# A change to a kernel

A Trainium2 kernel in Tile for eight cores. Each change is traced through the code before it is run; then its result is given, and at the end why.

## The inputs

From the reference program:

~~~python
D_MODEL = 1024
BATCH = 1
SEQ = 2048
DEPTH = 1
CHUNK = 64
N_HEADS_TOTAL = 16
HEAD_DIM = D_MODEL // N_HEADS_TOTAL
N_HEADS_A = 4
LEFT_CHUNKS = 8
BAND = (LEFT_CHUNKS + 1) * CHUNK
MAX_REL = 128
N_HEADS_B = 4
Q_BLOCK = 128
N_HEADS_C = 8
DECAY_LORA = D_MODEL // 16
AAA_LORA = D_MODEL // 16
GATE_LORA = D_MODEL // 8
WIDTH_A = N_HEADS_A * HEAD_DIM
WIDTH_B = N_HEADS_B * HEAD_DIM
WIDTH_C = N_HEADS_C * HEAD_DIM
MIX_WIDTH = WIDTH_A + WIDTH_B + WIDTH_C
COLS_A = 3 * WIDTH_A
COLS_B = 3 * WIDTH_B + N_HEADS_B
COLS_C = 3 * WIDTH_C + DECAY_LORA + AAA_LORA + GATE_LORA
IN_COLS = COLS_A + COLS_B + COLS_C
C_SPLITS = [int(s) for s in np.cumsum([WIDTH_C, WIDTH_C, WIDTH_C, DECAY_LORA, AAA_LORA])]
D_FF = ((8 * D_MODEL // 3 + 127) // 128) * 128
CONV_W = 3
RMS_EPS = 1e-6
LNX_EPS = 64e-5
NEG_INF = -1e30
kernel_name = "hybrid_chunked_fox_rwkv7_convglu"
_drawn_inputs = setup_float32
def setup_float32(seed: int = 0) -> dict:
    key = jax.random.key(0)
    ks = iter(jax.random.split(key, 32))
    nrm = lambda shape, s: jax.random.normal(next(ks), shape, jnp.float32) * s
    L = DEPTH
    return {
        "x": jax.random.normal(next(ks), (BATCH, SEQ, D_MODEL), jnp.float32),
        "mix_norm_g": 1.0 + nrm((L, D_MODEL), 0.02),
        "w_in": nrm((L, D_MODEL, IN_COLS), D_MODEL ** -0.5),
        "q_norm_a": 1.0 + nrm((L, HEAD_DIM), 0.02),
        "k_norm_a": 1.0 + nrm((L, HEAD_DIM), 0.02),
        "rel_bias": nrm((L, N_HEADS_A, 2 * MAX_REL + 1), 0.5),
        "q_norm_b": 1.0 + nrm((L, HEAD_DIM), 0.02),
        "k_norm_b": 1.0 + nrm((L, HEAD_DIM), 0.02),
        "forget_bias": 3.0 + nrm((L, N_HEADS_B), 0.5),
        "shift_mu": jax.random.uniform(next(ks), (L, COLS_C), jnp.float32),
        "w0": -2.0 + nrm((L, WIDTH_C), 0.5),
        "w2": nrm((L, DECAY_LORA, WIDTH_C), 0.5 * DECAY_LORA ** -0.5),
        "a0": nrm((L, WIDTH_C), 0.1),
        "a2": nrm((L, AAA_LORA, WIDTH_C), AAA_LORA ** -0.5),
        "g2": nrm((L, GATE_LORA, WIDTH_C), GATE_LORA ** -0.5),
        "k_k": 0.85 + nrm((L, N_HEADS_C, HEAD_DIM), 0.05),
        "k_a": 1.0 + nrm((L, N_HEADS_C, HEAD_DIM), 0.05),
        "r_k": nrm((L, N_HEADS_C, HEAD_DIM), 0.1),
        "lnx_g": 1.0 + nrm((L, WIDTH_C), 0.02),
        "lnx_b": nrm((L, WIDTH_C), 0.02),
        "w_out": nrm((L, MIX_WIDTH, D_MODEL), MIX_WIDTH ** -0.5),
        "ffn_norm_g": 1.0 + nrm((L, D_MODEL), 0.02),
        "w_up": nrm((L, D_MODEL, 2 * D_FF), D_MODEL ** -0.5),
        "conv_w": nrm((L, CONV_W, D_FF), CONV_W ** -0.5),
        "conv_b": nrm((L, D_FF), 0.02),
        "w_down": nrm((L, D_FF, D_MODEL), D_FF ** -0.5),
    }
def setup_float32(seed=0):
    import zlib
    import numpy as np
    out = dict(_drawn_inputs(seed))
    spreads = {}
    factors = {'mix_norm_g': 3.333,
     'q_norm_a': 8.0,
     'k_norm_a': 8.0,
     'rel_bias': 3.243,
     'q_norm_b': 8.0,
     'k_norm_b': 8.0,
     'w2': 2.832,
     'a0': 3.545,
     'k_k': 7.831,
     'lnx_g': 8.0,
     'lnx_b': 7.6,
     'ffn_norm_g': 3.843,
     'conv_b': 5.876}
    for name, (base, spread) in spreads.items():
        noise = np.random.default_rng([zlib.crc32(name.encode()), seed]).standard_normal(out[name].shape)
        drawn = base * np.exp(spread * noise) if base else spread * noise
        out[name] = __import__('jax').numpy.asarray(drawn.astype(out[name].dtype))
    for name, factor in factors.items():
        out[name] = (out[name] * factor).astype(out[name].dtype)
    return out
def setup_inputs():
    return {k: jnp.asarray(v).astype(jnp.bfloat16) for k, v in setup_float32(0).items()}
~~~

## The kernel

This version passes the check below. Parts that the changes do not touch are left out, as marked.

~~~python
from concourse import mybir
import concourse.bass as bass
from concourse.masks import make_identity
AF = mybir.ActivationFunctionType
OP = mybir.AluOpType
AX = mybir.AxisListType
bf = mybir.dt.bfloat16
f32 = mybir.dt.float32
NEG = -1e30
GROUPS = [list(range(8))]
EIGHT = ("core_a", "core_b", "hbm")
FOUR = ("core_a", "core_b")
# ... lines 13 to 27 left out
def kernel(tc, ins, outs):
# ... lines 29 to 49 left out
    def pst(tag=None, dt=f32):
        if tag is None:
            tag = "rsorsors"[turn[0] % 8]
            turn[0] += 1
        return ps.tile([128, 512 if dt == f32 else 1024], dt, tag=tag, name="pst" + tag, bufs=TAGB[tag])
# ... lines 55 to 66 left out
    kr = at(54592, [128, 1025], bf, "kr")
# ... lines 68 to 70 left out
    rr = at(R2 + 16384, [128, 1025], bf, "rr")
# ... lines 72 to 102 left out
    pool_region = contextlib.ExitStack()
    pool_region.enter_context(tc.manual_schedule(engines={POOL}))
# ... lines 105 to 127 left out
    rows = cst.tile([128, 3, 64], bf, name="rows")
# ... lines 129 to 153 left out
    nc.gpsimd.memset(blk[0:64, 0:64], 1.0)
    nc.gpsimd.memset(blk[64:128, 64:128], 1.0)
    vf = cst.tile([128, 115], f32, name="vf")
    vo = cst.tile([128, 16], f32, name="vo")
    rkv = cst.tile([128, 2], bf, name="rkv")
    nc.vector.memset(rkv[:], 0.0)
    def fold(W, act=False):
        for kt in range(8):
            if act:
                nc.scalar.activation(W[:, kt, :], W[:, kt, :], AF.Copy, scale=vf[:, kt:kt + 1])
            else:
                nc.vector.tensor_scalar(W[:, kt, :], W[:, kt, :], vf[:, kt:kt + 1], None, op0=OP.mult)
    rTs = [cst.tile([128, 4], f32, name=f"rT{i}") for i in range(4)]
    for t_ in (rr, kr):
        nc.vector.memset(t_[:, 0:1], 0.0)
    nc.vector.memset(rinv[:, 0:1], 1.0)
    kA = at(RX, [128, T], bf, "kA")
    kB = at(RX + 4096, [128, T], bf, "kB")
    qA = at(RX + 8192, [128, DC], bf, "qA")
    qB = at(RX + 10240, [128, DC], bf, "qB")
    vAB = at(RX + 12288, [128, 16, 2, 65], bf, "vAB")
    gls = at(RX + 16448, [128, T], bf, "gls")
    yAB = at(RX + 20544, [128, 8, 128], bf, "yAB")
    XO, PO, DO = RX + 22592, RX + 26688, RX + 29760
    vt = at(RX + 30592, [128, 16, 64], bf, "vt")
    rs = at(RX + 32640, [128, 1024], bf, "rs")
    ks = at(RX + 34688, [128, 1024], bf, "ks")
    rk = at(RX + 36736, [128, 1024], bf, "rk")
    was = at(RD + 14336, [128, T], bf, "was")
    fz = cst.tile([128, 16], f32, name="fz")
    xres = cst.tile([128, 8, 258], bf, name="xres")
    def proj(out, W, c0, rhs_of):
        for kt in range(8):
            mm(out, W[:, kt, c0:c0 + 128], rhs_of(kt), start=(kt == 0), stop=(kt == 7))
# ... lines 188 to 199 stand in the diff
    def rinv_of(tb, pp):
        c0 = 512 * tb
        nc.scalar.activation(rinv[:, 1 + c0:513 + c0], pp[:], AF.Ln, scale=1.0 / 1024, bias=epsb[:, 1:2])
        nc.scalar.activation(rinv[:, 1 + c0:513 + c0], rinv[:, 1 + c0:513 + c0], AF.Exp, scale=-0.5)
    def epsm_of(tb, pp):
        nc.vector.tensor_scalar(epsm[:, 512 * tb:512 * tb + 512], pp[:], 1e-6 / 1024, 1e-12, op0=OP.mult, op1=OP.add)
    def rT_of(tb):
        c0 = 512 * tb
        pr = pst("o")
        for j in range(4):
            mm(pr[:, j:j + 1], rinv[0:1, 1 + c0 + 128 * j:129 + c0 + 128 * j], onef[0:1, 0:1], start=(j == 0), stop=(j == 3))
        nc.vector.tensor_copy(rTs[tb][:], pr[:, 0:4])
    def values(tt):
        pv = pst("s")
        for kt in range(8):
            mm(pv[:, 0:193], xT[:, kt, 16 + 128 * tt:144 + 128 * tt], Wv[:, kt, :], start=(kt == 0), stop=(kt == 7))
        sc = rTs[tt // 4][:, tt % 4:tt % 4 + 1]
        nc.scalar.activation(vt[:, tt, :], pv[:, 0:64], AF.Copy, scale=sc)
        nc.scalar.activation(vAB[:, tt, :, 0:64], pv[:, 64:192].rearrange("p (a b) -> p a b", b=64), AF.Copy, scale=sc)
        nc.scalar.activation(fz[:, tt:tt + 1], pv[:, 192:193], AF.Copy, scale=sc)
    def squares(h, dve):
        xq = at(R2, [128, 8, 1024], bf, "xq")
        for kt in range(8):
            xs = xT[:, kt, 16 + 1024 * h:1040 + 1024 * h]
            if kt in dve:
                nc.vector.tensor_tensor(xq[:, kt, :], xs, xs, op=OP.mult)
            else:
                nc.scalar.activation(xq[:, kt, :], xs, AF.Square)
        return xq
    def ss_mm(pp, xq, kt, i):
        mm(pp[:], ones[:], xq[:, kt, 512 * i:512 * i + 512], start=(kt == 0), stop=(kt == 7))
    def rk_mm(pp, kt, tb):
        mm(pp[:], Wrk[:, kt, :], xT[:, kt, 16 + 512 * tb:528 + 512 * tb], start=(kt == 0), stop=(kt == 7))
    def lora_mm():
        pw = [pst("s"), pst("s")]
        for i in range(2):
            proj(pw[i][:, 0:257], Wl, 128 * i, lambda kt: xT[:, kt, bass.ds(pid * 256 + 15, 257)])
        return pw
    def lora(pw):
        ro = rinv[:, bass.ds(pid * 256, 257)]
        for i in range(2):
            nc.vector.tensor_tensor(lown[:, i, :], pw[i][:, 0:257], ro, op=OP.mult)
            nc.vector.tensor_scalar(lsh[:, i, :], lown[:, i, 1:257], vo[:, 7 + i:8 + i], None, op0=OP.mult)
            nc.vector.scalar_tensor_tensor(lsh[:, i, :], lown[:, i, 0:256], vf[:, 15 + i:16 + i], lsh[:, i, :], op0=OP.mult, op1=OP.add)
            if i == 0:
                nc.scalar.activation(lsh[0:64, 0, :], lsh[0:64, 0, :], AF.Tanh)
            else:
                nc.scalar.activation(lsh[:, 1, :], lsh[:, 1, :], AF.Sigmoid)
    def share():
        dst = [t_[:].rearrange("p (r c) -> p r c", r=8) for t_ in (was, gls)]
        with tc.collective(replica_groups=GROUPS, shared_outs=dst, sems=2) as cc:
            n_ = [cc.remote_dma_broadcast_einops(dst[i], lsh[:, i, :], remote_sem=cc.sems[i], repeat="R p c -> S p R c") for i in range(2)]
            for i in range(2):
                cc.wait_inc(cc.sems[i], n_[i], acquire=[dst[i]])
# ... lines 254 to 261 stand in the diff
            mm(pa_[64 * hf:64 * hf + 64, :], w2s[64:128, :], was[64:128, cc0:cc0 + 512])
        nc.scalar.activation(ld[:, 4 * q:4 * q + 4, 1:129], pz[:].rearrange("p (a b) -> p a b", b=128), AF.Sigmoid, bias=vf[:, 10:11])
        nc.scalar.activation(av[:, 4 * q:4 * q + 4, :], pa_[:].rearrange("p (a b) -> p a b", b=128), AF.Sigmoid, bias=vf[:, 11:12])
    def norm_sq(pp):
        sq = at(R2 + 36864, [128, 512], bf, "sq", bufs=2)
        nc.scalar.activation(sq[:], pp[:], AF.Square)
        return sq
    def norm_mm(sq, eps_ap, tag):
        p2 = pst(tag)
        mm(p2[:], blk[:], sq[:], start=True, stop=False)
        if len(eps_ap.shape) == 4:
            eps_ap = eps_ap.rearrange("p i o t -> p i (o t)")
            mm(p2[:].rearrange("p (i t) -> p i t", t=128), blk[:], eps_ap, start=False, stop=True)
        else:
            mm(p2[:], blk[:], eps_ap, start=False, stop=True)
        return p2
    def norm_fa(p2):
        fa = at(R2 + 32768, [128, 512], f32, "fa", bufs=2)
        nc.scalar.activation(fa[:], p2[:], AF.Ln, scale=1.0 / 64)
        nc.scalar.activation(fa[:], fa[:], AF.Exp, scale=-0.5)
        return fa
    def norm_out(pp, fa, gcol, dstA, dstB):
        nc.vector.scalar_tensor_tensor(dstA, pp[0:64, :], vf[0:64, gcol:gcol + 1], fa[0:64, :], op0=OP.mult, op1=OP.mult)
        nc.vector.scalar_tensor_tensor(dstB, pp[64:128, :], vf[64:128, gcol:gcol + 1], fa[64:128, :], op0=OP.mult, op1=OP.mult)
    def k_mm(tb, tag="r"):
        pk = pst(tag)
        proj(pk[:], Wk, 0, lambda kt: xT[:, kt, 16 + 512 * tb:528 + 512 * tb])
        return pk
    def k_eps(tb):
        return epsm[:, 512 * tb:512 * tb + 512]
    def q_eps(j):
        return epsm[:].rearrange("p (i two t) -> p i two t", two=2, t=128)[:, 4 * j:4 * j + 4, bass.ds(par, 1), :]
    def k_out(tb, pk, fa):
        norm_out(pk, fa, 17, kA[0:64, 512 * tb:512 * tb + 512], kB[0:64, 512 * tb:512 * tb + 512])
    def q_mm(j, tag):
        pq = pst(tag)
        own = xT[:, :, 16:16 + T].rearrange("p k (i two t) -> p k i two t", two=2, t=128)
        for kt in range(8):
            mm(pq[:].rearrange("p (i t) -> p i t", t=128), Wq[:, kt, :],
               own[:, kt, 4 * j:4 * j + 4, bass.ds(par, 1), :].rearrange("p i o t -> p i (o t)"), start=(kt == 0), stop=(kt == 7))
        return pq
    def q_out(j, pq, fa):
        norm_out(pq, fa, 18, qA[0:64, 512 * j:512 * j + 512], qB[0:64, 512 * j:512 * j + 512])
# ... lines 305 to 323 left out
    def vmix(q):
        sl = slice(8 * q, 8 * q + 8)
        nc.gpsimd.tensor_tensor(vs1[:, sl, :], vt[:, sl, :], omr[:].unsqueeze(1).to_broadcast([128, 8, 64]), op=OP.mult)
        nc.gpsimd.tensor_tensor(vs2[:, sl, :], vt[:, sl, :], rows[:, 0:1, :].to_broadcast([128, 8, 64]), op=OP.mult)
# ... lines 328 to 345 left out
    def prep_decay(q):
        cs = slice(4 * q, 4 * q + 4)
        nc.vector.tensor_tensor_scan(cl[:, cs].rearrange("p a b -> p (a b)"), m0[:].rearrange("p a b -> p (a b)"),
                                     ld[:, cs].rearrange("p a b -> p (a b)"), 0.0, op0=OP.mult, op1=OP.add)
        nc.vector.tensor_copy(cm[:, cs], cl[:, cs, 64])
        nc.vector.tensor_tensor(cl[:, cs], cl[:, cs], cm[:, cs].unsqueeze(2).to_broadcast([128, 4, 129]), op=OP.subtract)
# ... lines 352 to 355 left out
    def prep_k2(q):
        f = slice(512 * q, 512 * q + 512)
        avf = av[:, 4 * q:4 * q + 4].rearrange("p a b -> p (a b)")
        nc.gpsimd.tensor_scalar(k2[:, f], avf, vf[:, 13:14], vo[:, 5:6], op0=OP.mult, op1=OP.add)
        nc.gpsimd.tensor_tensor(k2[:, f], k2[:, f], ks[:, f], op=OP.mult)
    def prep(q):
        cs = slice(4 * q, 4 * q + 4)
        f = slice(512 * q, 512 * q + 512)
        rn = rns[q]
        avf = av[:, cs].rearrange("p a b -> p (a b)")
        nc.vector.scalar_tensor_tensor(kq[:, f], kq[:, f], float(2.0 ** 10), rn[:], op0=OP.mult, op1=OP.mult)
        nc.vector.tensor_tensor(ksq[:, f], kq[:, f], avf, op=OP.mult)
        nc.vector.tensor_tensor(Bt[:, cs], v4(ksq, q), Pi[:, cs], op=OP.mult)
        nc.vector.tensor_tensor(AR[:, cs, 0, :], v4(kq, q), P[:, cs, 0:128], op=OP.mult)
        nc.vector.tensor_tensor(AR[:, cs, 1, :], v4(rs, q), P[:, cs, 1:129], op=OP.mult)
        nc.vector.tensor_tensor(Kt[:, cs], v4(k2, q), Pi[:, cs], op=OP.mult)
    def prep_late(q):
# ... lines 373 to 377 left out
        nc.gpsimd.tensor_tensor(rk[:, f], rs[:, f], k2[:, f], op=OP.mult)
# ... lines 379 to 387 left out
    ss = [pst("r"), pst("r")]
    prk = [pst("s"), pst("s")]
    for kt in range(8):
        for i in range(2):
            ss_mm(ss[i], xq, kt, i)
        for i in range(2):
            rk_mm(prk[i], kt, i)
    pk = [None] * 4
    rinv_of(0, ss[0])
    epsm_of(0, ss[0])
    rinv_of(1, ss[1])
    epsm_of(1, ss[1])
# ... lines 400 to 407 left out
    pk[0] = k_mm(0)
    evac_rk(0, prk[0])
    rT_of(0)
    pk[1] = k_mm(1)
    evac_rk(1, prk[1])
    rT_of(1)
    fa0 = norm_mm(norm_sq(pk[0]), k_eps(0), "r")
    xq = squares(1, (0, 2, 4, 6, 7))
    values(0)
    values(1)
    fa1 = norm_mm(norm_sq(pk[1]), k_eps(1), "r")
    k_out(0, pk[0], norm_fa(fa0))
    values(2)
    k_out(1, pk[1], norm_fa(fa1))
    values(3)
# ... lines 423 to 431 left out
    gd(out=rows[:, 0, :], in_=mu_d[bass.ds(pid * 64 + 1024, 64)].partition_broadcast(128))
    gd(out=fb[:], in_=ins["forget_bias"][0].partition_broadcast(128))
    gd(out=rows[:, 1, :], in_=ins["lnx_g"][0].partition_broadcast(128))
    gd(out=rows[:, 2, :], in_=ins["lnx_b"][0].partition_broadcast(128))
# ... lines 436 to 456 left out
    identf = cst.tile([128, 128], f32, name="identf")
    make_identity(nc, identf[:])
    level_masks((4, 8, 16))
    flip = cst.tile([128, 128], bf, name="flip")
    nc.gpsimd.memset(flip[:], 0.0)
    nc.gpsimd.affine_select(out=flip[:], in_=flip[:], compare_op=OP.not_equal, fill=1.0, base=-127, pattern=[[1, 128]], channel_multiplier=1)
    cwide = cst.tile([128, 384], bf, name="cwide")
    nc.gpsimd.memset(cwide[:], 0.0)
    nc.gpsimd.affine_select(out=cwide[:], in_=cwide[:], compare_op=OP.is_ge, fill=NEG, base=128, pattern=[[-1, 384]], channel_multiplier=1)
    maskB = cst.tile([128, 256], bf, name="maskB")
    nc.gpsimd.tensor_copy(maskB[:], cwide[:, bass.ds(par * (-128) + 128, 256)])
    nc.gpsimd.tensor_copy(fbf[:], fb[:])
    nc.gpsimd.tensor_scalar(omr[:], rows[:, 0, :], -1.0, 1.0, op0=OP.mult, op1=OP.add)
    nc.gpsimd.tensor_copy(tabr[:, 0:511], tabr[:, 511:512].to_broadcast([1, 511]))
    gd(out=ext[:], in_=tabr[:])
    bandr = cst.tile([128, 640], bf, name="bandr")
    e0 = ext[:]
    nc.gpsimd.dma_start(out=bandr[:], in_=bass.AP(e0.tensor, e0.offset, [[1, 128], [1, 640]]))
    band = cst.tile([128, 640], bf, name="band")
    biasA = cst.tile([128, 768], bf, name="biasA")
    def bias_a():
        nc.gpsimd.memset(biasA[:], NEG)
        for c0, c1 in ((0, 512), (512, 640)):
            pf = pst("s")
            mm(pf[:, 0:c1 - c0], flip[:], bandr[:, c0:c1])
            nc.scalar.activation(band[:, c0:c1], pf[:, 0:c1 - c0], AF.Copy)
        nc.gpsimd.memset(band[0:64, 576:640], NEG)
        nc.gpsimd.memset(band[64:128, 0:64], NEG)
        nc.gpsimd.tensor_copy(biasA[:, bass.ds(par * 128, 640)], band[:])
    fold(Wl)
    fold(Wq)
    ss = [pst("r"), pst("r")]
    for kt in range(8):
        for i in range(2):
# ... lines 491 to 496 stand in the diff
    share()
    prk = [pst("r"), pst("r")]
    for i in range(2):
        for kt in range(8):
            rk_mm(prk[i], kt, 2 + i)
    for i in range(2):
# ... lines 503 to 539 stand in the diff
    Kt2 = at(RD + 24704, [128, 8, 128], bf, "Kt2")
    def scales():
        nc.vector.tensor_tensor(Dl[:, 0:7], cl[:, 0:7, 128], cm[:, 1:8], op=OP.add)
        nc.vector.memset(Dl[:, 7:8], 0.0)
        cmx = cst.tile([64, 1], f32, name="cmx")
        nc.vector.tensor_copy(cmx[:], cm[64:128, 0:1])
        nc.vector.tensor_tensor(Dl[0:64, 7:8], cl[0:64, 7, 128:129], cmx[:], op=OP.add)
    def scales_exp():
        nc.scalar.activation(Dl[:], Dl[:], AF.Exp, scale=E5)
    def scales_copy():
        nc.vector.tensor_copy(D[:, 0:8], Dl[0:64, :])
        nc.vector.tensor_copy(D[:, 8:16], Dl[64:128, :])
    Atok = at(RD + 12416, [128, 16, 2, 64], bf, "Atok")
    Bneg = at(RD + 16512, [128, 16, 64], bf, "Bneg")
    Ktok = at(RD + 18560, [128, 16, 64], bf, "Ktok")
    Hh = at(RD + 20608, [64, 16, 64], bf, "Hh")
    Rh = at(RD + 22656, [64, 16, 128], bf, "Rh")
    LM = at(R2, [128, 16, 4, 128], bf, "LM")
    TT = at(R2 + 16384, [128, 16, 128], bf, "TT")
    TN = at(R2 + 20480, [128, 16, 128], bf, "TN")
    AU = at(R2 + 24576, [128, 16, 2, 64], bf, "AU")
    Gt = at(R2 + 41088, [64, 16, 64], bf, "Gt")
    Na = at(R2 + 43136, [64, 8, 64], bf, "Na")
    dD = at(RX + 30592, [64, 16, 64], bf, "dD")
    Gc = at(RX + 32640, [64, 8, 64], bf, "Gc")
    Hc = at(RX + 33664, [64, 8, 64], bf, "Hc")
    b4 = lambda m_: m_[:].unsqueeze(1).to_broadcast([128, 4, 128])
    p4 = lambda p_: p_[:].rearrange("p (a b) -> p a b", b=128)
    qof = lambda grp: (grp % 2, grp // 2)
    def tok(q, k_):
        src, dst, sgn = ((lambda c_: AR[:, c_, 0, :], Atok[:, :, 0, :], 1.0), (lambda c_: Bt2[:, c_, :], Bneg[:], -1.0),
                         (lambda c_: Kt2[:, c_, :], Ktok[:], 1.0))[k_]
        pb = pst("r", bf)
        for i in range(4):
            nc.tensor.transpose(pb[:, 128 * i:128 * i + 128], src(4 * q + i), ident[:])
        pv4 = pb[:, 0:512].rearrange("p (c h k) -> p h c k", h=2, k=64)
        for hf in range(2):
            nc.scalar.activation(dst[:, 8 * hf + 4 * q:8 * hf + 4 * q + 4], pv4[:, hf], AF.Copy, scale=sgn)
    def lm_mm(grp):
        cs = [4 * grp + i for i in range(4)]
        sl = slice(4 * grp, 4 * grp + 4)
        for j in cs:
            hs = slice(64 * (j // 8), 64 * (j // 8) + 64)
            c_ = j % 8
            pl = pst("r")
            ar = AR[hs, c_, :, :].rearrange("p a b -> p (a b)")
            mm(pl[:, 0:256], Bt[hs, c_, :], ar)
            mm(pl[:, 256:512], Kt[hs, c_, :], ar)
            lmj = LM[:, j].rearrange("p a b -> p (a b)")
            if j % 2 == 0:
                nc.vector.tensor_tensor(lmj, pl[:], lmask[:].rearrange("p a b -> p (a b)"), op=OP.mult)
            else:
                nc.scalar.activation(lmj[:, 0:256], pl[:, 0:256], AF.Copy, scale=-1.0)
                nc.scalar.activation(lmj[:, 256:512], pl[:, 256:512], AF.Copy)
                l4 = lmj.rearrange("p (a b t) -> p a b t", b=2, t=128)
                nc.gpsimd.affine_select(out=l4, in_=l4, compare_op=OP.is_ge, fill=0.0, base=-1, pattern=[[0, 2], [1, 2], [1, 128]], channel_multiplier=-1)
    def lm_fin(grp):
        cs = [4 * grp + i for i in range(4)]
        sl = slice(4 * grp, 4 * grp + 4)
        sel = nc.gpsimd.affine_select(out=LM[:, sl, 0, :], in_=LM[:, sl, 0, :], compare_op=OP.not_equal, fill=1.0, base=0, pattern=[[0, 4], [1, 128]],
                                channel_multiplier=-1)
        nc.vector.tensor_tensor(TT[:, sl], LM[:, sl, 0, :], b4(m2T), op=OP.mult)
        pb = pst("r", bf)
        for i, j in enumerate(cs):
            nc.tensor.transpose(pb[:, 128 * i:128 * i + 128], TT[:, j, :], ident[:])
        nc.scalar.activation(TN[:, sl].rearrange("p a b -> p (a b)"), pb[:, 0:512], AF.Copy)
        return sel
# ... lines 607 to 636 left out
    def fin1(grp):
        cs = [4 * grp + i for i in range(4)]
        sl = slice(4 * grp, 4 * grp + 4)
        pa_ = pst("r")
        for i, j in enumerate(cs):
            mm(pa_[:, 128 * i:128 * i + 128], TT[:, j, :], Atok[:, j].rearrange("p a b -> p (a b)"))
        nc.scalar.activation(AU[:, sl].rearrange("p a b c -> p a (b c)"), p4(pa_), AF.Copy)
    def fin2(grp):
        cs = [4 * grp + i for i in range(4)]
        sl = slice(4 * grp, 4 * grp + 4)
        pg = pst("r")
        for i, j in enumerate(cs):
            mm(pg[0:64, 64 * i:64 * i + 64], AU[:, j, 0, :], Bneg[:, j, :])
        for i, j in enumerate(cs):
            mm(pg[0:64, 256 + 64 * i:320 + 64 * i], Bneg[:, j, :], AU[:, j, 1, :], start=True, stop=False)
            mm(pg[0:64, 256 + 64 * i:320 + 64 * i], Ktok[:, j, :], Vc[:, j, :], start=False, stop=True)
        pN = pst("r")
        for p in range(2):
            j = cs[2 * p]
            mm(pN[0:64, 64 * p:64 * p + 64], Bneg[:, j, :], AU[:, j, 0, :])
        f_ = lambda t_: t_.rearrange("p a b -> p (a b)")
        nc.vector.tensor_tensor(f_(Gt[:, sl]), pg[0:64, 0:256], f_(dD[:, sl]), op=OP.add)
        nc.scalar.activation(f_(Hh[:, sl]), pg[0:64, 256:512], AF.Copy)
        nc.vector.tensor_tensor(Na[:, 2 * grp:2 * grp + 2], pN[0:64, 0:128].rearrange("p (a b) -> p a b", b=64),
                                dD[:, sl].rearrange("p (a two) b -> p a two b", two=2)[:, :, 0, :], op=OP.add)
    def pair(grp):
        pc = pst("r")
        for p in range(2):
            j = 4 * grp + 2 * p
            mm(pc[0:64, 64 * p:64 * p + 64], Na[:, 2 * grp + p, :], Gt[:, j + 1, :])
        for p in range(2):
            j = 4 * grp + 2 * p
            mm(pc[0:64, 128 + 64 * p:192 + 64 * p], Gt[:, j + 1, :], Hh[:, j, :])
        nc.scalar.activation(Gc[:, 2 * grp:2 * grp + 2].rearrange("p a b -> p (a b)"), pc[0:64, 0:128], AF.Copy)
        nc.vector.tensor_tensor(Hc[:, 2 * grp:2 * grp + 2], pc[0:64, 128:256].rearrange("p (a b) -> p a b", b=64),
                                Hh[:, 4 * grp:4 * grp + 4].rearrange("p (a two) b -> p a two b", two=2)[:, :, 1, :], op=OP.add)
# ... lines 673 to 705 left out
    def forget_d():
        for i in range(3):
            ch = cst.tile([16, 128], bf, name=f"ch{i}")
            nc.vector.tensor_copy(ch[:], cr[:])
            if i < 2:
                nc.vector.tensor_tensor(cr[:], cr[:], ch[:], op=OP.subtract)
            last_row = nc.gpsimd.dma_start(out=kB[65 + i:66 + i, :].rearrange("o (a b) -> o a b", b=128), in_=ch[:])
        return last_row
# ... lines 714 to 724 left out
    r16 = lambda i_: rows[:, i_:i_ + 1, :].to_broadcast([128, 16, 64])
# ... lines 726 to 740 left out
    def out_norm(q):
        qs = slice(8 * q, 8 * q + 8)
        y_ = pys[q][:].rearrange("p (a b) -> p a b", b=64)
        nc.scalar.activation(ysq[:, qs, :], y_, AF.Square)
        nc.vector.reduce_sum(s2[:, qs], ysq[:, qs, :], axis=AX.X)
        nc.scalar.activation(s2[:, qs], s2[:, qs], AF.Ln, scale=1.0 / 64, bias=epsb[:, 0:1])
        nc.scalar.activation(s2[:, qs], s2[:, qs], AF.Exp, scale=-0.5)
    def out_gate(q):
        qs = slice(8 * q, 8 * q + 8)
        y_ = pys[q][:].rearrange("p (a b) -> p a b", b=64)
        b_ = yb[:, qs, :]
        nc.vector.tensor_tensor(b_, y_, s2[:, qs].unsqueeze(2).to_broadcast([128, 8, 64]), op=OP.mult)
        nc.vector.tensor_tensor(b_, b_, GG[:, qs, :], op=OP.mult)
        nc.vector.tensor_tensor(ypad[:, qs, bass.ds(par * 64, 64)], b_, BB[:, qs, :], op=OP.add)
    def out_send(q):
        pb = pst("r", bf)
        for i in range(8):
            nc.tensor.transpose(pb[:, 128 * i:128 * i + 128], ypad[:, 8 * q + i, :], ident[:])
        nc.scalar.activation(sendC[:, 4 * q:4 * q + 4, 2:258], pb[:].rearrange("p (a b) -> p a b", b=256), AF.Copy)
    odd = lambda t_, q: t_[:, 8 * q:8 * q + 8, :].rearrange("p (a two) b -> p a two b", two=2)
    pys = [None, None]
    def inner(q):
        pys[q] = pst("r")
        for i in range(8):
            j = 8 * q + i
            o = pys[q][:, 64 * i:64 * i + 64]
            mm(o, LM[:, j, 1, :], AU[:, j, 1, :], start=(i == 0), stop=False)
            mm(o, LM[:, j, 3, :], Vc[:, j, :], start=False, stop=False)
    def state(m):
        pS = pst("r")
        mm(pS[0:64, 0:64], Gc[:, m, :], Sp[:, 2 * m, :])
        nc.vector.tensor_tensor(Sp[:, 2 * m + 2, :], pS[0:64, 0:64], Hc[:, m, :], op=OP.add)
    def outer(q):
        pO = pst("r")
        for i in range(4):
            mm(pO[0:64, 64 * i:64 * i + 64], Gt[:, 8 * q + 2 * i, :], Sp[:, 8 * q + 2 * i, :])
        nc.vector.tensor_tensor(odd(Sp, q)[:, :, 1, :], pO[0:64, 0:256].rearrange("p (a b) -> p a b", b=64), odd(Hh, q)[:, :, 0, :], op=OP.add)
    def finish(q):
        for i in range(8):
            j = 8 * q + i
# ... lines 781 to 787 stand in the diff
            if k_ + 1 < len(steps):
                Xn = level_x(*steps[k_ + 1])
            level_u(n, g_, Xk, k_ % 2 == 1)
            yield
            if 8 <= k_ < 14:
                tok((k_ - 8) // 3, (k_ - 8) % 3)
            if k_ in (14, 15):
                gate_mm(k_ - 14)
            if k_ == 16:
                bonus()
            if 17 <= k_ < 21:
# ... lines 799 to 814 stand in the diff
        pair(3)
        state(1)
        fin3(1)
        yield
        state(2)
        inner(0)
        yield
        state(3)
        outer(0)
        yield
        fin3(2)
        state(4)
        yield
        finish(0)
        state(5)
        yield
        out_norm(0)
        fin3(3)
        yield
        state(6)
        yield
        out_gate(0)
        inner(1)
        yield
        outer(1)
        yield
        finish(1)
        yield
        out_norm(1)
        out_send(0)
        yield
        yield
        out_gate(1)
        yield
        yield
        out_send(1)
        nc.vector.tensor_copy(sendC[:, 1:8, 0:2], sendC[:, 0:7, 256:258])
        with tc.collective(replica_groups=GROUPS, shared_outs=[recvC[:]], sems=1) as cc:
            (rv,) = cc.sems
            n_ = cc.remote_dma_broadcast_einops(recvC[:], sendC[:], remote_sem=rv, rearrange="R p S c -> S p R c")
            cc.wait_inc(rv, n_, acquire=[recvC[:]])
        yield
    seq = (4, 8, 16, 32, 64, 128)
    def rn_exp(q):
# ... lines 859 to 911 stand in the diff
        mx = at(DO, [128, 4], f32, "mx", bufs=4)
        mb = at(DO + 128, [128, 1], bf, "mb", bufs=4)
        for b_ in range(nbank):
            bl = blocks[4 * b_:4 * b_ + 4]
            w_ = 128 * len(bl)
            pS = pst("s")
            ms = [x_ for x_ in range(len(bl)) if 4 * b_ + x_ >= m_from]
            mm(pS[:, 0:w_], q_t[:, 128 * i:128 * i + 128], k_t[:, 128 * bl[0]:128 * bl[0] + w_], start=True, stop=not ms)
            if ms:
                mo = (4 * b_ + ms[0] - m_from) * 128
                mm(pS[:, 128 * ms[0]:w_], ident[:], m_ap[:, mo:mo + w_ - 128 * ms[0]], start=False, stop=True)
            nc.vector.reduce_max(mb[:] if nbank == 1 else mx[:, b_:b_ + 1], pS[:, 0:w_], axis=AX.X)
            if b_ == nbank - 1 and nbank > 1:
                nc.vector.reduce_max(mb[:], mx[:, 0:nbank], axis=AX.X)
            yield mb
    def max_row(i, q_t, mb):
        po = pst("o")
        mm(po[0:1, 128:256], mb[:], ident[:])
        nc.vector.tensor_copy(q_t[64:65, 128 * i:128 * i + 128], po[0:1, 128:256])
        return po
    def pass2(po, i, q_t, k_t, v_t, blocks, m_ap, m_from, ycol):
        nb = len(blocks)
        nbank = (nb + 3) // 4
        held = None
        def weigh(b_, bl, pT):
            for x_, kb in enumerate(bl):
                mm(po[:, 0:65], pT[:, 128 * x_:128 * x_ + 128], vAB[:, kb, v_t, :], start=(b_ == 0 and x_ == 0),
                   stop=(b_ == nbank - 1 and x_ == len(bl) - 1))
        for b_ in range(nbank):
            bl = blocks[4 * b_:4 * b_ + 4]
            w_ = 128 * len(bl)
            pS = pst("s")
            for x_, kb in enumerate(bl):
                o = pS[:, 128 * x_:128 * x_ + 128]
                g_ = 4 * b_ + x_
                mm(o, k_t[:, 128 * kb:128 * kb + 128], q_t[:, 128 * i:128 * i + 128], start=True, stop=g_ < m_from)
                if g_ >= m_from:
                    mm(o, m_ap[:, 128 * (g_ - m_from):128 * (g_ - m_from) + 128], ident[:], start=False, stop=True)
            pT = at(PO, [128, 512], bf, "pT", bufs=3)
            nc.scalar.activation(pT[:, 0:w_], pS[:, 0:w_], AF.Exp)
            if held:
                weigh(*held)
            held = (b_, bl, pT)
            yield
        weigh(*held)
        rc = at(DO + 320, [128, 1], f32, "rc", bufs=2)
        nc.vector.reciprocal(rc[:], po[:, 64:65])
        nc.vector.tensor_scalar(yAB[:, i, ycol:ycol + 64], po[:, 0:64], rc[:, 0:1], None, op0=OP.mult)
        yield
    jobs = []
    for i in range(8):
        ab = list(range(max(0, 2 * i - 4), 2 * i + 2))
        mA = biasA[:, 128 * (6 - len(ab)):768]
        jobs.append(((i, qA, kA, ab, mA, 0), (i, qA, kA, 0, ab, mA, 0, 0)))
# ... lines 966 to 972 stand in the diff
            a_ = pass1(*jobs[t_][0]) if t_ < 16 else iter(())
            c_ = pass2(pos[t_ - 2], *jobs[t_ - 2][1]) if t_ >= 2 else iter(())
            first = True
            go_a = go_c = True
            while go_a or go_c:
                r_ = next(a_, None)
                go_a = r_ is not None
                if go_a:
                    mbs[t_] = r_
                if first and 1 <= t_ < 17:
                    j_ = jobs[t_ - 1][0]
                    pos[t_ - 1] = max_row(j_[0], j_[1], mbs[t_ - 1])
                first = False
                go_c = next(c_, 0) is None
                yield
    wu = []
    wo = at(RO, [128, 8, 1024], bf, "wo")
    wud = ins["w_up"][0].rearrange("(k p) (g c) -> p k g c", p=128, g=2)
    def late_loads(rows_in):
        wod = ins["w_out"][0]
        wl = []
        wl.append(nc.sync.dma_start(out=wo[0:64, 0:4, :], in_=wod[0:256, :].rearrange("(h p) c -> p h c", p=64)))
        wl.append(nc.sync.dma_start(out=wo[64:128, 0:4, :], in_=wod[256:512, :].rearrange("(h p) c -> p h c", p=64)))
        wl.append(nc.sync.dma_start(out=wo[:, 4:8, :], in_=wod[512:1024, :].rearrange("(h p) c -> p h c", p=128)))
        wu.append(at(R1, [128, 8, 2, 1408], bf, "wu0"))
        for s_ in range(2):
            for g_ in range(2):
                wl.append(nc.sync.dma_start(out=wu[0][:, :, g_, 704 * s_:704 * s_ + 704], in_=wud[:, :, g_, 704 * s_:704 * s_ + 704]))
        tc.add_manual_dep(wl[0].ins, rows_in.ins.name, mybir.DependencyInfo(mybir.DependencyClass.Sync, mybir.DependencyReason.DATA), reason="small loads first")
        for a_, b_ in zip(wl[1:], wl[:-1]):
            tc.add_manual_dep(a_.ins, b_.ins.name, NOSYNC, reason="load order")
        nc.gpsimd.memset(ypad[:], 0.0)
        nc.gpsimd.memset(sendC[:, 0, 0:2], 0.0)
        nc.gpsimd.memset(sendAB[:, 0, 0:2], 0.0)
# ... lines 1007 to 1039 stand in the diff
            nc.gpsimd.tensor_copy(xres[:], xT[:, :, bass.ds(pid * 256 + 14, 258)])
            late_loads(hold["rows"])
    g1, g2 = steps, attend()
    for k_ in range(80):
        next(g1, None)
        if k_ % 2:
            side(k_ // 2)
        if k_ >= 6:
            next(g2, None)
    for g_ in (g1, g2):
        for _ in g_:
            pass
    pb = pst("s", bf)
    for i in range(8):
        nc.tensor.transpose(pb[:, 128 * i:128 * i + 128], yAB[:, i, :], ident[:])
    nc.vector.tensor_copy(sendAB[:, :, 2:130], pb[:].rearrange("p (a b) -> p a b", b=128))
    nc.vector.tensor_copy(sendAB[:, 1:8, 0:2], sendAB[:, 0:7, 128:130])
    region.close()
    il.close()
    act = at(RX, [128, NF, 256], bf, "act")
    x1 = at(RX + 11264, [128, 8, 258], f32, "x1")
    x1b = at(RX + 19520, [128, 8, 258], bf, "x1b")
    x1q = at(RX + 23648, [128, 8, 258], bf, "x1q")
    h2 = at(RX + 27776, [128, 8, 258], bf, "h2")
    r2 = at(RX + 31904, [128, 258], f32, "r2")
    mAB = at(RX + 32960, [128, 4, 258], bf, "mAB")
    mC = at(RX + 35040, [128, 4, 258], bf, "mC")
    rC = recvC[:].rearrange("p (h two) c -> p h two c", two=2)
    nc.vector.tensor_tensor(mC[:], rC[:, :, 0, :], rC[:, :, 1, :], op=OP.add)
    with tc.collective(replica_groups=GROUPS, shared_outs=[recvAB[:]], sems=1) as cc:
        (rv,) = cc.sems
        n_ = cc.remote_dma_broadcast_einops(recvAB[:], sendAB[:], remote_sem=rv, rearrange="R p S c -> S p R c")
        cc.wait_inc(rv, n_, acquire=[recvAB[:]])
    rAB = recvAB[:].rearrange("p (h two) c -> p h two c", two=2)
# ... lines 1074 to 1076 left out
    wu.append(at(R2, [128, 8, 2, 1408], bf, "wu1"))
    prev = None
    dmas = []
    for s_ in range(2):
        for g_ in range(2):
            dmas.append(nc.sync.dma_start(out=wu[1][:, :, g_, 704 * s_:704 * s_ + 704],
                                          in_=wud[:, :, g_, 1408 + 704 * s_:1408 + 704 * s_ + 704]))
    wd = at(RD, [128, NF, 1024], bf, "wd")
    wdd = ins["w_down"][0].rearrange("(k p) c -> p k c", p=128)
    for s_ in range(2):
        dmas.append(nc.sync.dma_start(out=wd[:, 11 * s_:11 * s_ + 11, :], in_=wdd[:, 11 * s_:11 * s_ + 11, :]))
    for a_, b_ in zip(dmas[1:], dmas[:-1]):
        tc.add_manual_dep(a_.ins, b_.ins.name, NOSYNC, reason="load order")
# ... lines 1090 to 1129 left out
    for tt in range(2):
        for ch in range(2):
            po = pst()
            for c_ in range(4):
                cc_ = 4 * ch + c_
                mm(po[:, 128 * c_:128 * c_ + 128], x1b[:, cc_, 2 + 128 * tt:130 + 128 * tt], ident[:], start=(c_ == 0), stop=False)
            for f_ in range(NF):
                mm(po[:], act[:, f_, 128 * tt:128 * tt + 128], wd[:, f_, 512 * ch:512 * ch + 512], start=False, stop=(f_ == NF - 1))
# ... lines 1138 to 1144 left out
            nc.sync.dma_start(out=ov[:, tt, :, 512 * ch:512 * ch + 512], in_=every[:])
    est.close()
~~~

## The check

Each version is built for the chip and then run in the instruction-level simulator with its race detector on. The run must end, and the outputs must be finite and agree with the reference within bounds. A version can fail by a data race, a semaphore race, a deadlock, NaN or inf, wrong values, a read of memory that it has not written, or a refusal by the build. The simulator fills memory that was never written with NaN and refuses most reads of bytes that still belong to an earlier tile. Tile gives a tile its slot at its first write; tiles of one tag take their slots in the order in which the code first writes them, while other ready work may be reordered; a deadlock over slots is found when the kernel is built.

## Change 1, to the kernel above

~~~diff
--- before.py
+++ after.py
@@ -188,12 +188,14 @@
     def shift(dst, src, mcol, n0, n1):
         nc.vector.tensor_scalar(dst[:, n0:n1], src[:, 1 + n0:1 + n1], vo[:, mcol - 8:mcol - 7], None, op0=OP.mult)
         nc.vector.scalar_tensor_tensor(dst[:, n0:n1], src[:, n0:n1], vf[:, mcol:mcol + 1], dst[:, n0:n1], op0=OP.mult, op1=OP.add)
-    def evac_rk(tb, prk):
+    def evac_rk(tb, prk, what=None):
         c0 = 512 * tb
         rb = rinv[:, 1 + c0:513 + c0]
         hf, o = tb // 2, (tb % 2) * 512
-        nc.vector.tensor_tensor(kr[64 * hf:64 * hf + 64, 1 + o:513 + o], prk[64:128, :], rb[64:128, :], op=OP.mult)
-        nc.vector.tensor_tensor(rr[64 * hf:64 * hf + 64, 1 + o:513 + o], prk[0:64, :], rb[0:64, :], op=OP.mult)
+        if what in (None, 0):
+            nc.vector.tensor_tensor(kr[64 * hf:64 * hf + 64, 1 + o:513 + o], prk[64:128, :], rb[64:128, :], op=OP.mult)
+        if what in (None, 1):
+            nc.vector.tensor_tensor(rr[64 * hf:64 * hf + 64, 1 + o:513 + o], prk[0:64, :], rb[0:64, :], op=OP.mult)
         if tb == 1:
             nc.vector.tensor_copy(kr[64:128, 0:1], kr[0:64, 1024:1025])
             nc.vector.tensor_copy(rr[64:128, 0:1], rr[0:64, 1024:1025])
@@ -254,8 +256,8 @@
     ld = at(RD + 18432, [128, 8, 129], f32, "ld")
     av = at(RD + 22560, [128, 8, 128], bf, "av")
     def gates(q):
-        pz = pst("r")
-        pa_ = pst("r")
+        pz = pst("r" if q == 0 else "s")
+        pa_ = pst("s")
         for hf in range(2):
             cc0 = 1024 * hf + 512 * q
             mm(pz[64 * hf:64 * hf + 64, :], w2s[0:64, :], was[0:64, cc0:cc0 + 512])
@@ -491,6 +493,8 @@
             ss_mm(ss[i], xq, kt, i)
     rinv_of(2, ss[0])
     rinv_of(3, ss[1])
+    epsm_of(2, ss[0])
+    epsm_of(3, ss[1])
     nc.scalar.preload_act_table_set("sigmoid_and_others")
     pw = lora_mm()
     lora(pw)
@@ -503,37 +507,31 @@
         c0 = 1024 + 512 * i
         for j in range(4):
             nc.sync.dma_start(out=rTs[2 + i][:, j:j + 1], in_=rinv[0:1, 1 + c0 + 128 * j:129 + c0 + 128 * j].unsqueeze(2))
-    for i in range(2):
-        evac_rk(2 + i, prk[i])
-    for i in range(2):
-        epsm_of(2 + i, ss[i])
-    for tt in range(4, 7):
-        values(tt)
-    bias_a()
-    pk[2] = k_mm(2, "o")
-    for q in range(2):
+    def keys(q):
         f = slice(512 * q, 512 * q + 512)
         shift(ks, kr, 9, 512 * q, 512 * q + 512)
         nc.vector.tensor_scalar(kq[:, f], ks[:, f], vf[:, 12:13], None, op0=OP.mult)
         nc.vector.tensor_tensor(ksq[:, f], kq[:, f], kq[:, f], op=OP.mult)
-    values(7)
-    sq2 = norm_sq(pk[2])
-    pk[3] = k_mm(3, "o")
-    sq3 = norm_sq(pk[3])
-    vmix(0)
-    gates(0)
-    gates(1)
     rns = []
-    for q in range(2):
+    def norm_k(q):
         pn = pst("r")
         mm(pn[:], blk[:], ksq[:, 512 * q:512 * q + 512])
         rn = at(R2 + 20480, [128, 512], f32, "rn", bufs=2)
         nc.vector.tensor_scalar(rn[:], pn[:], 1e-24, float(2.0 ** 20), op0=OP.max, op1=OP.mult)
         rns.append(rn)
+    evac_rk(2, prk[0], 0)
+    gates(0)
+    gates(1)
     back = nc.scalar.preload_act_table_set("natural_log_exp_and_others")
     prep_k2(0)
-    prep_k2(1)
-    pool_region.close()
+    keys(0)
+    evac_rk(3, prk[1], 0)
+    evac_rk(2, prk[0], 1)
+    pk[2] = k_mm(2, "o")
+    norm_k(0)
+    evac_rk(3, prk[1], 1)
+    prep_decay(0)
+    pk[3] = k_mm(3, "o")
     Dl = cst.tile([128, 8], f32, name="Dl")
     D = cst.tile([64, 16], f32, name="D")
     Bt2 = at(RD + 22656, [128, 8, 128], bf, "Bt2")
@@ -781,7 +779,11 @@
             mm(pys[q][:, 64 * i:64 * i + 64], Rh[:, j, :], Sp[:, j, :], start=False, stop=(i == 7))
     def recurrence():
         order = (0, 2, 1, 3)
-        steps = [(n, g_) for n in seq for g_ in (order if n < 128 else (0, 1, 2, 3))]
+        steps = [(4, 0), (4, 2)]
+        for a_, b_ in zip(seq[1:], seq[:-1]):
+            steps += [(a_, 0), (b_, 1), (a_, 2), (b_, 3)]
+        steps += [(128, 1), (128, 3)]
+        done = []
         Xn = level_x(*steps[0])
         for k_, (n, g_) in enumerate(steps):
             Xk = Xn
@@ -799,16 +801,17 @@
                 mv(order[k_ - 17])
             if n == 128:
                 fin1(g_)
-                if g_ > 0:
+                done.append(g_)
+                if len(done) > 1:
                     yield
-                    fin2(g_ - 1)
+                    fin2(done[-2])
                     yield
-                if g_ > 1:
-                    pair(g_ - 2)
+                if len(done) > 2:
+                    pair(done[-3])
             yield
         fin2(3)
         yield
-        pair(2)
+        pair(1)
         state(0)
         fin3(0)
         yield
@@ -859,53 +862,60 @@
         nc.scalar.activation(rns[q][:], rns[q][:], AF.Ln)
         nc.scalar.activation(rns[q][:], rns[q][:], AF.Exp, scale=-0.5)
         decay_exp(q)
-    prep_decay(0)
+    rn_exp(0)
     shift(rs, rr, 8, 0, 512)
+    keys(1)
+    values(4)
+    values(5)
+    prep_k2(1)
+    norm_k(1)
+    prep(0)
+    bias_a()
+    values(6)
+    values(7)
+    vmix(0)
+    pool_region.close()
+    lm_mm(0)
+    prep_decay(1)
+    rn_exp(1)
+    sq2 = norm_sq(pk[2])
+    shift(rs, rr, 8, 512, 1024)
+    lm_mm(2)
+    sq3 = norm_sq(pk[3])
+    prep(1)
+    lm_fin(0)
     pq0 = q_mm(0, "s")
-    rn_exp(0)
-    prep(0)
+    p2 = norm_mm(sq2, k_eps(2), "r")
+    fk2 = norm_fa(p2)
+    lm_fin(2)
     values(8)
-    values(9)
-    prep_decay(1)
-    lm_mm(0)
-    shift(rs, rr, 8, 512, 1024)
-    rn_exp(1)
+    p3 = norm_mm(sq3, k_eps(3), "r")
+    k_out(2, pk[2], fk2)
     sq0 = norm_sq(pq0)
-    lm_mm(2)
-    values(10)
-    p2 = norm_mm(sq2, k_eps(2), "r")
-    lm_fin(0)
-    prep(1)
-    fk2 = norm_fa(p2)
-    p2 = norm_mm(sq0, q_eps(0), "s")
-    values(11)
-    lm_fin(2)
-    fa0 = norm_fa(p2)
-    k_out(2, pk[2], fk2)
     lm_mm(1)
-    p3 = norm_mm(sq3, k_eps(3), "r")
-    values(12)
-    q_out(0, pq0, fa0)
     steps = recurrence()
     def step():
         next(steps)
         next(steps)
     step()
+    fk3 = norm_fa(p3)
+    values(9)
+    p2 = norm_mm(sq0, q_eps(0), "s")
     lm_mm(3)
-    fk3 = norm_fa(p3)
-    values(13)
-    pq1 = q_mm(1, "s")
+    k_out(3, pk[3], fk3)
+    step()
+    fa0 = norm_fa(p2)
     lm_fin(1)
-    values(14)
+    values(10)
+    pq1 = q_mm(1, "o")
+    q_out(0, pq0, fa0)
     step()
+    values(11)
+    values(12)
+    last = lm_fin(3)
     sq1 = norm_sq(pq1)
-    k_out(3, pk[3], fk3)
-    values(15)
-    last = lm_fin(3)
-    step()
     il = contextlib.ExitStack()
     il.enter_context(tc.issue_after(last.ins))
-    vmix(1)
     def pass1(i, q_t, k_t, blocks, m_ap, m_from):
         nb = len(blocks)
         nbank = (nb + 3) // 4
@@ -966,7 +976,7 @@
         ib = 7 - i
         bb = list(range(2 * ib + 2))
         jobs.append(((ib, qB, kB, bb, maskB, 2 * ib), (ib, qB, kB, 1, bb, maskB, 2 * ib, 64)))
-    jobs = [jobs[0], jobs[2]] + [jobs[x_] for y_ in range(6) for x_ in (2 * y_ + 1, 2 * y_ + 4)] + [jobs[13], jobs[15]]
+    jobs = [jobs[x_] for x_ in (0, 2, 4, 6, 1, 8, 3, 10, 5, 12, 7, 14, 9, 11, 13, 15)]
     def attend():
         mbs, pos = {}, {}
         for t_ in range(18):
@@ -1007,33 +1017,38 @@
     hold = {}
     def side(i_):
         if i_ == 0:
+            for tt in range(13, 16):
+                values(tt)
+            hold["p2"] = norm_mm(sq1, q_eps(1), "s")
+        elif i_ == 1:
             forget_a()
             scales()
-            hold["p2"] = norm_mm(sq1, q_eps(1), "s")
-        elif i_ == 1:
+            hold["fa"] = norm_fa(hold["p2"])
+            vmix(1)
+        elif i_ == 2:
             forget_ln()
             scales_exp()
-            hold["fa"] = norm_fa(hold["p2"])
-        elif i_ == 2:
+            q_out(1, pq1, hold["fa"])
+        elif i_ == 3:
             forget_add()
             scales_copy()
-            q_out(1, pq1, hold["fa"])
             prep_late(0)
             prep_late(1)
             level_masks((32, 64, 128))
             nc.gpsimd.tensor_tensor(dD[:], ident[0:64, 0:64].unsqueeze(1).to_broadcast([64, 16, 64]),
                                     D[:].unsqueeze(2).to_broadcast([64, 16, 64]), op=OP.mult)
-        elif i_ == 3:
+        elif i_ == 4:
             forget_b()
             vshift(0)
-        elif i_ == 4:
+        elif i_ == 5:
             forget_c()
             vshift(1)
-        elif i_ == 5:
+        elif i_ == 6:
+            hold["rows"] = forget_d()
+        elif i_ == 7:
             vmean(0)
-            hold["rows"] = forget_d()
-        elif i_ == 6:
             vmean(1)
+        elif i_ == 8:
             pgv = pst("s", bf)
             nc.tensor.transpose(pgv[:, 0:96], vrows2[:], ident[0:96, 0:96])
             nc.vector.tensor_copy(vf[:, 19:115], pgv[:, 0:96])
~~~

### Trace

1. The diff, hunk by hunk.
 - `evac_rk` gains `what`: 0 writes only `kr`, 1 only `rr`.
 - `gates`: `pa_` moves to tag "s", and `pz` is "r" for q=0, else "s".
 - `epsm_of(2)` and `epsm_of(3)` move up, directly after `rinv_of`.
 - The straight-line block becomes `keys(q)` and `norm_k(q)`. It is reordered around `evac_rk`, `gates`, `prep_k2(0)`, `k_mm` and `prep_decay(0)`. `bias_a`, `values(4..7)`, `vmix(0)`, `prep_k2(1)` and `pool_region.close()` move down.
 - `recurrence`: a new `steps` list, a `done` list for `fin2`/`pair`, and a last `pair(1)`.
 - The preparation section is reordered, and `pq1` takes tag "o".
 - `jobs` is permuted; `side` work shifts by one call, and `values(13..15)` moves to `side(0)`.

2. `evac_rk`. For tb=2, hf=1 and o=0, so `kr[64:128, 1:513]` is written; for tb=3 it is `kr[64:128, 513:1025]`. The calls (2,0), (3,0), (2,1), (3,1) cover both tensors. The boundary copies under `if tb == 1` run with `what=None`, as before. Nothing is lost.

3. PSUM tag "r" near `gates`. Writes in order: ss0, ss1, prk0, prk1, pz(0), pn(0). The string `"rsorsors"` suggests three r, three s and two o banks; `TAGB` itself is left out. Does prk1 wait for something later? It needs an ss slot, whose last readers `rinv_of` and `epsm_of` now stand before it. pz(0) takes the other ss slot. pn(0) can use prk0's, because `evac_rk(2, prk[0], 1)` precedes `norm_k(0)`, or pz(0)'s. For "s": pw0, pw1, pa(0), pz(1), pa(1). The pw tiles end in `lora(pw)`. No cycle appears here.

4. The reordered block, name by name. `evac_rk(2, prk[0], 0)` completes the `kr` columns that `keys(0)` needs: `shift(ks, kr, 9, 0, 512)` reads `kr[:, 0:513]`, partitions 0-63 from tb 0 and 64-127 from tb 2. `gates(0)` writes `av[:, 0:4]` from the shared `was`. The next lines are:
 `prep_k2(0)`
 `keys(0)`
 `prep_k2(0)` runs two Pool instructions. The first computes `k2[:, 0:512]` from `avf` with `vf[:, 13:14]` and `vo[:, 5:6]`; `av` has been written by `gates(0)`. The second is `nc.gpsimd.tensor_tensor(k2[:, f], k2[:, f], ks[:, f], op=OP.mult)` and reads `ks[:, 0:512]`.

5. Who writes `ks[:, 0:512]` before that read? The declaration `ks = at(RX + 34688, [128, 1024], bf, "ks")` writes nothing. The only printed writer is `shift(ks, kr, 9, 512 * q, 512 * q + 512)`, formerly in the inline loop `for q in range(2):` above `prep_k2(0)`. That loop is removed. Its replacement sits inside `keys(q)`, which is first called on the line after `prep_k2(0)`. At the read, `ks` has therefore had no write under its name. No earlier `keys` call exists, and `norm_k`, `gates` and `evac_rk` do not touch `ks`.

6. Could the scheduler mend this by moving `keys(0)` ahead? Dependencies follow the order in which the code traces accesses. A read traced first makes the later write of `ks` wait for it (write after read); it gives the read no dependence on that write. The Pool queue is also inside `pool_region`, which is still open there. So on every schedule the multiply reads `ks` before `keys(0)` fills it. A tile also receives its slot at its first write, and none has happened. The bytes at RX + 34688 are unwritten as `ks`, so they are NaN filler or an earlier tile's remains.

7. The second half: `keys(1)`, then `values(4)`, `values(5)`, then `prep_k2(1)`. There `ks[:, 512:1024]` is written first. Only q=0 is wrong.

8. `recurrence`. The steps are (4,0), (4,2), (8,0), (4,1), (8,2), (4,3), (16,0), and so on, ending (128,0), (64,1), (128,2), (64,3), (128,1), (128,3): 24, as before. `level_x` is issued one step ahead, so a group's consecutive levels must be at least two indices apart. The closest are (4,0) at 0 with (8,0) at 2, and (64,3) at 21 with (128,3) at 23; both hold. The third `step()` issues `level_x(4,1)`, after `lm_fin(1)`. (4,3) at index 5 is issued at k_=4 in the main loop, after `lm_fin(3)`. `done` becomes [0,2,1,3]: fin2 of 0, 2, 1 and pair of 0, 2, then `fin2(3)`, `pair(1)`, and the existing `pair(3)`. All four are covered.

9. Later moves of `side`. `level_masks((32, 64, 128))` now runs at k_=7. The first `level_x(32,0)`, index 10, is issued in recurrence step 9, main k_=12. `prep_late` at k_=7 precedes `tok` at k_=11. `dD` lies over `vt` (RX + 30592) and is written in `side(3)`, after the last printed reader `vmix(1)` in `side(1)`. `values(13..15)` come before that in `side(0)`. `TN` covers `rn` (R2 + 20480), and `prep(1)` now stands before `lm_fin(0)`. `TT` covers `rr`, whose last `shift` also precedes `lm_fin(0)`. These close.

10. Tag "o" for `pq1`. `pk[2]` and `pk[3]` end at their `k_out` calls, both before `q_mm(1, "o")`. `q_out(1, ...)` is in `side(2)` at k_=5, and attention starts at k_=6, so the two o slots are free for `max_row`. Closed.

11. Weighing. The fault of steps 4 to 6 is certain on every schedule and comes early: `prep_k2(0)` multiplies by `ks[:, 0:512]` before any instruction has written it. Left to run, NaN or stale values would travel through `k2` into `Kt`. The read itself is met first, and the check refuses such a read of unwritten memory by a Pool multiply. Tile might instead refuse it at the build, which is less likely. Every other change traced holds. The forecast is a read of memory never written.

Verdict before the run: it reads memory that it has not written, or goes out of bounds (chance of passing: 3 in 100).

### Result

The version read memory that it had not written, or went out of bounds.

~~~text
concourse.bass_interp.WorkerFailure: Worker process crashed during simulation: 1 (exit code 1), 2 (exit code 1), 3 (exit code 1), 4 (exit code 1), 5 (exit code 1), 6 (exit code 1), 7 (exit code 1), 8 (exit code 1)
Worker 1 raised RuntimeError: Attempt to read data for sbuf tensor ks_225 (id: 49) accessed memory that's uninitialized
(The other workers' errors are in this exception's `raised`, and on stderr.)
~~~

## Trying a fix

Steps 4 to 6 of the trace already found this fault: `ks_225` is the `ks` tile, and the read of its uninitialized bytes fits the second Pool instruction of `prep_k2(0)`. A repair must write `ks[:, 0:512]` before that read in trace order; moving `keys(0)` one line up does so and keeps the rest of the new order.

~~~diff
--- before.py
+++ after.py
@@ -524,6 +524,6 @@
     gates(1)
     back = nc.scalar.preload_act_table_set("natural_log_exp_and_others")
+    keys(0)
     prep_k2(0)
-    keys(0)
     evac_rk(3, prk[1], 0)
     evac_rk(2, prk[0], 1)
~~~

`keys(0)` now fills `ks[:, 0:512]` first, from `kr` columns that `evac_rk(0, prk[0])` and `evac_rk(2, prk[0], 0)` have written, so the Pool multiply waits for it. The later pair `keys(1)`, `prep_k2(1)` is already in that order. The swap adds no tile and no PSUM demand. The risk left is a second fault that the early stop hid, in the overlapping tiles or the left-out lines; the steps recounted show none. Chance of passing: 85 in 100.

The patched version passed the check.

The run confirms the swap in the simulator; it was not run on a chip. The patch cures the fault: the Pool multiply now waits for the Vector writes of `ks`. The change keeps everything but the order of these two calls. The forecast's two `evac_rk` calls do not fill all that `keys(0)` reads: column 0 of `kr` comes from `nc.vector.memset(t_[:, 0:1], 0.0)` and, on partitions 64 to 127, from `evac_rk(1, prk[1])`.

## Why change 1 failed

The rule that decides the case is that a read of unwritten memory by an instruction such as this Pool multiply is refused; that a version can fail by such a read comes from the check's description. In the passing kernel the inline loop `for q in range(2):` ran both shifts before `prep_k2(0)`, and that protected the read. A chip would be harmed too: by the code, `k2` would be formed from whatever bytes lay there and would pass into `Kt` and `rk`.

The trace in hindsight. The forecast was right. Steps 5 and 6 decided it, and they hold. Step 10 holds as far as the code shows: its count of two "o" slots rests on `TAGB`, which is left out. Step 8 is wrong if its "k_=4 in the main loop" means the main loop's own counter: 4 is the index inside `recurrence`, and that `level_x(4,3)` is issued at main k_=2, still after `lm_fin(3)`. Step 1's "`side` work shifts by one call" is too broad: `norm_mm(sq1, ...)`, its `norm_fa` and `q_out(1, ...)` keep their calls, while `vmean(0)` and the transpose of `vrows2` move by two. Step 4 leaves out the same column 0 of `kr`: partitions 64 to 127 of it come from `evac_rk(1, prk[1])`, not from tb 2, and partitions 0 to 63 from the memset. None of these slips touches the forecast. Steps 3 and 8 also rest partly on left-out lines (`TAGB`, `level_x`, `level_u`). Since the patched version, which differs only in the order of the two calls, passed, the doubts over slots, the recurrence order and the `side` moves are settled for the simulator.

To carry over. When an inline loop is turned into a helper and its calls are interleaved with others, check for every part of a buffer that it alone filled that the call which writes that part stands before the first read of it, including reads by helpers on another engine such as `prep_k2`.
